# A change to a kernel

A Trainium2 kernel in raw Bass. Each change is traced through the code before it is run; then its result is given, and at the end why.

## The inputs

From the reference program:

~~~python
D_MODEL = 1024
BATCH = 1
SEQ = 2048
DEPTH = 1
DEC_BATCH = 8
DEC_SEQ = 8
PAST_LEN = 512
PAGE_SIZE = 128
D_ATTN = D_MODEL // 2
D_HGRN = D_MODEL - D_ATTN
D_MIX = D_ATTN + D_HGRN
A_HEADS = 4
A_DV = D_ATTN // A_HEADS
A_DQK = A_DV // 2
ROT_DIM = A_DQK // 4
ROPE_THETA = 500000.0
H_HEADS = 4
H_DK = D_HGRN // H_HEADS
H_DV = D_HGRN // H_HEADS
HGRN_CHUNK = 64
Q_BLOCK = 128
EPS = 1e-6
kernel_name = "hymba_diffattn_hgrn2_step"
_drawn_inputs = setup_inputs
def setup_inputs(seed: int = 0) -> dict:
    key = jax.random.key(seed)
    ks = jax.random.split(key, 20)
    n_pages = PAST_LEN // PAGE_SIZE
    n_used = DEC_BATCH * n_pages
    n_pool = n_used + max(1, n_used // 4)
    f32 = jnp.float32
    d_in = 2 * A_HEADS * 2 * A_DQK + A_HEADS * A_DV + D_ATTN + 2 * H_HEADS * H_DK + H_HEADS * H_DV + D_HGRN
    page_table = jax.random.permutation(ks[5], n_pool)[:n_used].reshape(DEC_BATCH, n_pages).astype(jnp.int32)
    return {
        "x_prompt": jax.random.normal(ks[0], (BATCH, SEQ, D_MODEL), f32),
        "x_sample": jax.random.normal(ks[1], (DEC_BATCH, DEC_SEQ, D_MODEL), f32),
        "cache_k": jax.random.normal(ks[2], (DEPTH, n_pool, PAGE_SIZE, A_HEADS, 2 * A_DQK), f32),
        "cache_v": jax.random.normal(ks[3], (DEPTH, n_pool, PAGE_SIZE, A_HEADS, A_DV), f32),
        "state_hgrn": 0.5 * jax.random.normal(ks[4], (DEPTH, DEC_BATCH, H_HEADS, H_DK, H_DV), f32),
        "page_table": page_table,
        "norm_g": 1.0 + 0.02 * jax.random.normal(ks[6], (DEPTH, D_MODEL), f32),
        "w_in": jax.random.normal(ks[7], (DEPTH, D_MODEL, d_in), f32) * D_MODEL ** -0.5,
        "q_norm_g": 1.0 + 0.02 * jax.random.normal(ks[8], (DEPTH, A_DQK), f32),
        "k_norm_g": 1.0 + 0.02 * jax.random.normal(ks[9], (DEPTH, A_DQK), f32),
        "lambda_q1": 0.1 * jax.random.normal(ks[10], (DEPTH, A_DQK), f32),
        "lambda_k1": 0.1 * jax.random.normal(ks[11], (DEPTH, A_DQK), f32),
        "lambda_q2": 0.1 * jax.random.normal(ks[12], (DEPTH, A_DQK), f32),
        "lambda_k2": 0.1 * jax.random.normal(ks[13], (DEPTH, A_DQK), f32),
        "subln_g": 1.0 + 0.02 * jax.random.normal(ks[14], (DEPTH, A_DV), f32),
        "hgrn_lb_logits": 0.1 * jax.random.normal(ks[15], (DEPTH + 1, H_HEADS * H_DK), f32),
        "hgrn_norm_g": 1.0 + 0.02 * jax.random.normal(ks[16], (DEPTH, H_DV), f32),
        "w_out": jax.random.normal(ks[17], (DEPTH, D_MIX, D_MODEL), f32) * D_MIX ** -0.5,
    }
def setup_inputs(seed=0):
    import zlib
    import numpy as np
    out = dict(_drawn_inputs(seed))
    spreads = {}
    factors = {'q_norm_g': 8.0,
     'lambda_q1': 200.0,
     'lambda_q2': 59.648,
     'subln_g': 138.518,
     'hgrn_norm_g': 103.83,
     'lambda_k2': 8.0}
    for name, (base, spread) in spreads.items():
        noise = np.random.default_rng([zlib.crc32(name.encode()), seed]).standard_normal(out[name].shape)
        drawn = base * np.exp(spread * noise) if base else spread * noise
        out[name] = __import__('jax').numpy.asarray(drawn.astype(out[name].dtype))
    for name, factor in factors.items():
        out[name] = (out[name] * factor).astype(out[name].dtype)
    return out
~~~

## The kernel

This version passes the check below. Parts that the changes do not touch are left out, as marked.

~~~python
from contextlib import ExitStack
import numpy as np
import concourse.bass as bass
from concourse import mybir
ALU = mybir.AluOpType
ACT = mybir.ActivationFunctionType
AX = mybir.AxisListType
F32 = mybir.dt.float32
F32R = mybir.dt.float32r
BF16 = mybir.dt.bfloat16
I32 = mybir.dt.int32
P = 128
# ... lines 13 to 16 left out
NP = SEQ // P
NT = NP + 1
GW = 512
NG = 8
H = 4
DQ = 64
DV = 128
# ... lines 24 to 51 left out
def after(eng, sem, count):
    if not isinstance(count, int) or count > 0:
        eng.wait_ge(sem, count)
# ... lines 55 to 81 left out
def level_views(ap, width):
    v = ap.rearrange("p (n two w) -> p n two w", two=2, w=width // 2)
    n = v.shape[1]
    ref = v[:, :, 0, width // 2 - 1:width // 2].broadcast_to([P, n, width // 2])
    return v[:, :, 0, :], v[:, :, 1, :], ref
def decay_differences(dve, b, lv, blocks, last, n0=0):
# ... lines 88 to 93 left out
    first = pair[:, :, 0:1].broadcast_to([P, pair.shape[1], 2])
# ... lines 95 to 98 left out
    end = run[:, :, last - 1:last].broadcast_to([P, run.shape[1], last])
# ... lines 100 to 108 left out
def leaf_products(dve, lv, q, k):
    n = q.shape[1]
    dve.tensor_tensor(lv[:, LEAF_Q:LEAF_QE + 1, :], lv[:, LEAF_Q:LEAF_QE + 1, :], q[:, None, :].broadcast_to([P, 2, n]), ALU.mult)
    return dve.tensor_tensor(lv[:, LEAF_K:LEAF_KD + 1, :], lv[:, LEAF_K:LEAF_KD + 1, :], k[:, None, :].broadcast_to([P, 2, n]), ALU.mult)
# ... lines 113 to 121 left out
def pass_projections(nc, io, keep, first):
    with ExitStack() as ctx:
        def sb(name, shape, dt=F32):
            return ctx.enter_context(nc.sbuf_tensor("h_" + name, shape, dt))
        def sem(name):
            return ctx.enter_context(nc.semaphore("h_" + name))
# ... lines 128 to 158 left out
        state = sb("state", [P, H, DV])
# ... lines 160 to 169 left out
        ng = sb("ng", [P, DV])
# ... lines 171 to 176 left out
        s = {n: sem(n) for n in (
# ... lines 178 to 183 left out
            "o_rs", "o_norm", "o_g", "o_out")}
        s["w_staged"] = [sem(f"w_staged{b}") for b in range(PIECES)]
        s["proj"] = [sem(f"proj{g}") for g in range(8)]
        for n in ("xs_load", "x2_store", "x2_load", "store_q"):
            s[n] = [sem(f"{n}{p}") for p in range(2)]
# ... lines 189 to 197 left out
        def _(sp):
# ... lines 199 to 243 left out
            def broadcast(name):
                return io[name].partition_broadcast(P).rearrange("p a b -> p (a b)")
# ... lines 246 to 270 left out
            sp.dma_start(ng[:, :], broadcast("hgrn_norm_g")).then_inc(s["consts"], 16)
# ... lines 272 to 313 left out
            def store(t):
                sp.wait_ge(s["o_out"], t + 1)
                sp.dma_start(io["mr_s"][t * P:(t + 1) * P, :], o_out).then_inc(s["store"], 16)
            for t in range(2, NT):
                again(t)
                if t >= 3:
                    store(t - 3)
            store(NP - 2)
# ... lines 322 to 333 left out
            store(NP - 1)
# ... lines 335 to 341 left out
        def _(pool):
            def scale_x(t):
                pool.wait_ge(s["xs_load"][t % 2], 16 * (t // 2 + 1))
                pool.tensor_tensor(xs[t % 2], xs[t % 2], wg[:, :, None].broadcast_to([P, KD, P]), ALU.mult).then_inc(s["x_scaled"], 1)
            def rotate(t):
                n, q = place[t], qk[:, t % 2]
                pool.wait_ge(s["qk_norm"], 2 * n + 2)
                pool.tensor_tensor(q.rearrange("p (a h) d -> p a h d", a=2), q.rearrange("p (a h) d -> p a h d", a=2),
                                   qkg[:, :, None, :].broadcast_to([P, 2, 8, DQ]), ALU.mult).then_inc(s["qk_g"], 1)
                pool.wait_ge(s["qk_g"], n + 1)
                tile = rope[:, t:t + 1, :]
                cc = tile[:, :, 0:2 * HALF].broadcast_to([P, 16, 2 * HALF])
                lo = tile[:, :, 2 * HALF:3 * HALF].broadcast_to([P, 16, HALF])
                hi = tile[:, :, 3 * HALF:4 * HALF].broadcast_to([P, 16, HALF])
# ... lines 356 to 382 left out
            def gated_at_the_end(t, pt):
                g3 = gate[:, pt].rearrange("p (h v) -> p h v", h=H)
                pool.wait_ge(s["gate"], t + 1)
                pool.tensor_tensor(g3, g3, ng[:, None, :].broadcast_to([P, H, DV]), ALU.mult).then_inc(s["o_g"], 1)
                pool.wait_ge(s["o_g"], t + 1)
                pool.wait_ge(s["o_norm"], t + 1)
                pool.tensor_tensor(o_out, o_out, gate[:, pt], ALU.mult).then_inc(s["o_out"], 1)
            def gated(t, pt):
                pool.wait_ge(s["o_norm"], t + 1)
                o3 = o_out.rearrange("p (h v) -> p h v", h=H)
                pool.tensor_tensor(o3, o3, ng[:, None, :].broadcast_to([P, H, DV]), ALU.mult).then_inc(s["o_g"], 1)
                pool.wait_ge(s["o_g"], t + 1)
# ... lines 395 to 402 left out
        def _(act):
# ... lines 404 to 560 left out
            def o_stats(t):
                act.wait_ge(s["av"], 4 * t + 4)
                after(act, s["store"], 16 * t)
                act.activation(o_out, ops.rearrange("p h v -> p (h v)"), ACT.Square).then_inc(s["o_sq"], 1)
                act.wait_ge(s["o_ss"], t + 1)
                act.activation(oss[:, 1], oss[:, 0], ACT.Sqrt, bias=eps[:, 0:1], scale=1.0 / DV).then_inc(s["o_root"], 1)
# ... lines 567 to 603 left out
        def _(dve):
# ... lines 605 to 632 left out
            def norm_qk(t):
# ... lines 634 to 640 left out
                for g in range(2):
                    dve.tensor_tensor(qk[:, p, 8 * g:8 * g + 8], bank[g + 4 * p].rearrange("p (a b) -> p a b", b=DQ),
                                      ss[:, 2, 8 * g:8 * g + 8, None].broadcast_to([P, 8, DQ]), ALU.mult).then_inc(s["qk_norm"], 1)
            def forget_and_map_constants():
# ... lines 645 to 647 left out
                dve.tensor_tensor(lbt[:, 3:5], lbt[:, 0:2], lbt[:, 2, None, :].broadcast_to([P, 2, H]), ALU.subtract).then_inc(s["lb"], 1)
# ... lines 649 to 657 left out
                dve.tensor_tensor(lbt[:, 3:5], lbt[:, 3:5], lbt[:, 5, None, :].broadcast_to([P, 2, H]), ALU.mult).then_inc(s["lb"], 1)
# ... lines 659 to 747 left out
            def o_norm(t):
                o3 = o_out.rearrange("p (h v) -> p h v", h=H)
                dve.wait_ge(s["o_sq"], t + 1)
                dve.tensor_reduce(oss[:, 0], o3, AX.X, ALU.add).then_inc(s["o_ss"], 1)
# ... lines 752 to 754 left out
                dve.tensor_tensor(o3, ops, oss[:, 2, :, None].broadcast_to([P, H, DV]), ALU.mult).then_inc(s["o_norm"], 1)
# ... lines 756 to 797 left out
        def _(pe):
# ... lines 799 to 880 left out
            def out_rows(t, pt, h):
# ... lines 882 to 886 left out
                pe.matmul(ops[:, h, :], att[:, h % 2], v_tok[:, pt, h * DV:(h + 1) * DV], start=True, stop=False)
# ... lines 888 to 895 left out
            def gains(t, pt):
                pe.wait_ge(s["kd_tok"], t + 1)
                pe.wait_ge(s["qT"], t + 2)
                for h in range(H):
                    mm = pe.matmul(tps[:, h, :], kd_tok[:, h * P:(h + 1) * P], v_tok[:, pt, h * DV:(h + 1) * DV],
# ... lines 901 to 940 left out
TILES = list(range(1, NP, 2)) + list(range(NP - 2, -1, -2))
def pass_attention(nc, io, keep, first, ahead):
    with ExitStack() as ctx:
        def sb(name, shape, dt=F32):
            return ctx.enter_context(nc.sbuf_tensor("p_" + name, shape, dt))
        def sem(name):
            return ctx.enter_context(nc.semaphore("p_" + name))
# ... lines 948 to 950 left out
        buf, landed = ahead
        K_hi, K_lo = (sb(n, [P, H, SEQ], F32R) for n in ("K_hi", "K_lo"))
        V = sb("V", [P, NP, H * DV])
        raw_rows, left = first
        qk_in = [raw_rows[:, r * GW:(r + 1) * GW] for r in range(3)] + [sb("qk_in", [P, GW])[:, :]]
        Q_hi = [sb(f"Q_hi{p}", [P, H, P], F32R) for p in range(2)]
        Q_lo = [sb(f"Q_lo{p}", [P, H, P], F32R) for p in range(2)]
        sc = [sb(f"scores{m}", [P, 4 - m, SEQ]) for m in range(2)]
        WT = sb("WT", [P, 2, 4, P])
        added = sb("added", [P, 5 * P])
        mx = sb("mx", [P, 2, 2, 4])
        nmx = sb("nmx", [P, 2, 2])
        ls = sb("ls", [P, 2, 2, H])
        rl = sb("rl", [P, H])
        coef = sb("coef", [P, H])
        r0 = sb("r0", [P, H])
        ob = sb("ob", [P, 2, H * DV])
        sps = [ps(f"sps{n}", [P, 512]) for n in range(4)]
        tps = [ps(f"tps{n}", [P, 4, P]) for n in range(2)]
        ops = [ps(f"ops{n}", [P, H, DV]) for n in range(2)]
        s = {n: sem(n) for n in ("v_load0", "v_load1", "v_load2", "v_load3", "mask_load", "zero", "hi",
# ... lines 972 to 978 stand in the diff
        place = {i: u for u, i in enumerate(TILES)}
        chunks = [[(c, min(512, (i + 1) * P - c)) for c in range(0, (i + 1) * P, 512)] for i in TILES]
        raw, tile_raw = [], {}
        for u, i in enumerate(TILES):
            new = [("k", t) for t in range(max((-1, *TILES[:u])) + 1, i + 1)] + [("q", i)]
            tile_raw[u] = range(len(raw), len(raw) + len(new))
            raw += new
        def prepared(n):
            u, h = divmod(n, H)
            return tile_raw[u + 1][h - 1:h] if h and u + 1 < NP else ()
        raw_use, first_sc, first_wt, n_use, n_wt = {}, {}, {}, 0, 0
        for r in tile_raw[0]:
            raw_use[r] = n_use
            n_use += 1
        for n in range(n_heads):
            u, h = divmod(n, H)
            for r in prepared(n):
                raw_use[r] = n_use
# ... lines 997 to 999 left out
            n_wt += len(chunks[u])
        first_wt[n_heads] = n_wt
        def n_chunks(n):
            return len(chunks[n // H]) if 0 <= n < n_heads else 0
        def width(n):
            return (TILES[n // H] + 1) * P
        def split_out(r):
            kind, t = raw[r]
            if kind == "k":
                return K_hi[:, :, t * P:(t + 1) * P], K_lo[:, :, t * P:(t + 1) * P]
            p = place[t] % 2
            return Q_hi[p][:, :, :], Q_lo[p][:, :, :]
        @block.sync
        def _(sp):
            def load(r):
                if r >= 4:
                    sp.wait_ge(s["sps_full"], raw_use[r - 4] + 1)
                kind, t = raw[r]
# ... lines 1018 to 1024 stand in the diff
            sp.wait_ge(s["left_tiles"], 16 * NP)
            sp.wait_ge(s["left_tail"], 96)
            sp.dma_start(added[:, 4 * P:5 * P], io["causal"]).then_inc(s["mask_load"], 16)
            load(3)
            load_v(0)
            def output_loads():
                for i in range(2):
                    sp.dma_start(buf["mr"][:, i], io["mr_s"][i * P:(i + 1) * P, :]).then_inc(landed["mr_load"][i], 16)
                    sp.dma_start(buf["ga"][:, i], io["ga_s"][i * P:(i + 1) * P, :]).then_inc(landed["ga_load"][i], 16)
                for n in range(4):
                    ks, cols = w_piece(n)
                    sp.dma_start(w_stage_of(buf["S"])[:, n], io["w_out"].rearrange("(k p) n -> p k n", p=P)[:, ks, cols])\
                      .then_inc(landed["w_load"][n], 16)
            at = 4
            for u in range(NP):
                if u == NP - 4:
                    output_loads()
                if 1 <= u < 4:
                    load_v(u)
                while at < len(raw) and at - 4 <= tile_raw[u][-1]:
                    load(at)
                    at += 1
# ... lines 1047 to 1054 stand in the diff
            pool.wait_ge(s["left_tail"], 96)
            pool.memset(added[:, 0:4 * P], 0.0).then_inc(s["zero"], 1)
        @block.scalar
        def _(act):
            def split_hi(r):
                k = raw_use[r]
                act.wait_ge(s["sps_full"], k + 1)
                kind, t = raw[r]
                if kind == "q" and place[t] >= 2:
                    act.wait_ge(s["sps_full"], first_sc[H * (place[t] - 1)])
                act.activation(split_out(r)[0], sps[k % 4][:, :].rearrange("p (h t) -> p h t", h=H), ACT.Copy).then_inc(s["hi"], 1)
            def exp_row(n, m):
                u, h = divmod(n, H)
                act.wait_ge(s["neg_max"], n + 1)
                row = sc[m][:, n % (4 - m), 0:width(n)]
                act.activation(row, row, ACT.Exp, bias=nmx[:, n % 2, m:m + 1],
                               accum_out=ls[:, u % 2, m, h:h + 1]).then_inc(s["exp"], 1)
            def weights_out(n, c):
# ... lines 1073 to 1095 left out
        def _(dve):
# ... lines 1097 to 1114 left out
                                                 ALU.add, ALU.max, mx[:, n % 2, m, c:c + 1]).then_inc(s["sps_read"], 1)
                dve.wait_ge(s["sps_read"], first_sc[n] + 2 * len(chunks[u]))
                if n >= 2:
                    dve.wait_ge(s["exp"], 2 * n - 2)
                dve.tensor_reduce(nmx[:, n % 2, :], mx[:, n % 2, :, 0:last + 1], AX.X, ALU.max, negate=True).then_inc(s["neg_max"], 1)
            def combine(n):
                u, h = divmod(n, H)
                dve.wait_ge(s["exp"], 2 * n + 2)
                dve.reciprocal(rl[:, h:h + 1], ls[:, u % 2, 1, h:h + 1]).then_inc(s["recip"], 1)
                dve.wait_ge(s["recip"], n + 1)
                dve.tensor_scalar(coef[:, h:h + 1], rl[:, h:h + 1], ls[:, u % 2, 0, h:h + 1], nlam[:, 0:1],
                                  ALU.mult, ALU.mult).then_inc(s["coef"], 1)
                w = width(n)
                dve.wait_ge(s["coef"], n + 1)
                dve.scalar_tensor_tensor(out=sc[0][:, n % 4, 0:w], in0=sc[1][:, n % 3, 0:w], scalar=coef[:, h:h + 1],
                                         in1=sc[0][:, n % 4, 0:w], op0=ALU.mult, op1=ALU.add).then_inc(s["weights"], 1)
            def out_rows(u):
                dve.reciprocal(r0[:, :], ls[:, u % 2, 0, :]).then_inc(s["r0"], 1)
# ... lines 1133 to 1139 stand in the diff
            for r in tile_raw[0]:
                split_lo(r)
            dve.wait_ge(s["mask_load"], 16)
            for n in range(n_heads + 4):
                if 2 <= n < n_heads + 2:
                    combine(n - 2)
                if n < n_heads:
                    for r in prepared(n):
                        split_lo(r)
                    rows(n)
                if n >= 4 and n % H == H - 1:
                    out_rows((n - 4) // H)
        @block.tensor
        def _(pe):
            def prep(r):
                k = raw_use[r]
                if r < 3:
                    pe.wait_ge(s["raw"], 48)
# ... lines 1158 to 1188 left out
            def values(n, c):
# ... lines 1190 to 1196 left out
                for b in range(w // P):
                    kb = c0 // P + b
                    mm = pe.matmul(ops[u % 2][:, h, :], WT[:, g % 2, b, :], V[:, kb, h * DV:(h + 1) * DV],
                                   start=(kb == 0), stop=(kb == TILES[u]))
# ... lines 1201 to 1227 left out
def pass_samples_output(nc, io, keep, ahead):
    with ExitStack() as ctx:
        def sb(name, shape, dt=F32):
            return ctx.enter_context(nc.sbuf_tensor("f_" + name, shape, dt))
        def sem(name):
            return ctx.enter_context(nc.semaphore("f_" + name))
# ... lines 1234 to 1257 left out
        part = sb("part", [P, 2, DV])
# ... lines 1259 to 1265 left out
        buf, landed = ahead
# ... lines 1267 to 1270 left out
        v_own = sb("v_own", [P, DEC_B, DV])
# ... lines 1272 to 1278 left out
        r_ng = sb("r_ng", [P, DV])
        o_in, ga, mr = sb("o_in", [P, 2, GW]), buf["ga"], buf["mr"]
# ... lines 1281 to 1283 left out
        ng = sb("ng", [P, 2, DV])
# ... lines 1285 to 1297 left out
        rps = ps("rps", [P, H, DV])
        ups = ps("ups", [P, 4, DV])
        s = {n: sem(n) for n in ("pages", "new", "consts", "zero", "sign", "new_ps", "Q", "K_new", "kc", "vc", "kT_ps", "kT", "scores",
                                 "row_max", "neg_max", "exp", "recip", "coef", "pT_ps", "pT", "outs", "part", "part_store", "w_hi", "w_lo",
                                 "lf_load", "qk_load", "load", "state_load", "eps", "cumsum", "diff", "decay", "ebc", "level_operands",
                                 "leaf_q", "leaf_k", "levels", "masked", "att", "kdT_ps", "kd_tok", "q_own", "v_own", "av", "gain_ps",
                                 "scaled", "state", "r_sq", "r_ss", "r_root", "r_rs", "r_norm", "r_g", "r_out", "r_store", "state_store",
                                 "ng", "ng_scaled", "o_sq", "o_ss", "o_root", "o_rs", "o_norm", "o_g", "gated", "mT_ps", "mT_hi",
                                 "mT_lo", "y_ps", "y", "maps", "sum", "sum_store")}
        s.update(landed)
        for n in ("o_load", "x_load", "store"):
            s[n] = [sem(f"{n}{p}") for p in range(2)]
        block = open_block(nc, ctx, s.values())
        @block.sync
        def _(sp):
            def load(dst, src, done):
                sp.dma_start(dst, src).then_inc(s[done], 16)
            def load_y(i, half=None):
                p, rows = i % 2, P if i < NP else NS
                r = slice(i * P, i * P + rows)
                if i >= 2:
                    sp.wait_ge(s["mT_ps"], 2 * i - 2)
                if i == NP:
                    sp.wait_ge(s["sum_store"], 16)
                    sp.wait_ge(s["r_store"], 16)
                if half != 1:
                    sp.dma_start(o_in[0:rows, p], io["o_s"][r, :]).then_inc(s["o_load"][p], 16)
                if half != 0:
                    sp.dma_start(mr[0:rows, p], io["mr_s"][r, :]).then_inc(s["mr_load"][p], 16)
                    if i >= 2:
                        sp.wait_ge(s["gated"], i - 1)
                    sp.dma_start(ga[0:rows, p], io["ga_s"][r, :]).then_inc(s["ga_load"][p], 16)
            def load_x(i):
                p, rows = i % 2, P if i < NP else NS
                if i >= 2:
                    sp.wait_ge(s["store"][p], 16 * (i // 2))
                sp.dma_start(xt[0:rows, p], io["x"][i * P:i * P + rows, :]).then_inc(s["x_load"][p], 16)
            def store_y(i):
                sp.wait_ge(s["y"], 2 * i + 2)
                if i < NP:
                    sp.dma_start(io["y_p"][i * P:(i + 1) * P, :], xt[:, i % 2]).then_inc(s["store"][i % 2], 16)
                else:
                    sp.dma_start(io["y_s"], xt[0:NS, i % 2]).then_inc(s["store"][i % 2], 16)
            def load_w(n):
                ks, cols = w_piece(n)
                if n >= 4:
                    sp.wait_ge(s["w_lo"], n - 3)
                sp.dma_start(w_stage[:, n % 4], io["w_out"].rearrange("(k p) n -> p k n", p=P)[:, ks, cols]).then_inc(s["w_load"][n % 4], 16)
            def page_rows(j, g):
                page = sp.value_load(pages[0:1, j * NPG + g:j * NPG + g + 1], min_val=0, max_val=N_POOL - 1)
                return bass.ds(page * PAGE, PAGE)
            def keys(j):
                if j >= 1:
                    sp.wait_ge(s["kT_ps"], 4 * j)
                for g in range(NPG):
                    sp.dma_start(kc[:, g], io["cache_k"][page_rows(j, g), :]).then_inc(s["kc"], 16)
            def vals(j):
                if j >= 1:
                    sp.wait_ge(s["outs"], j)
                for g in range(NPG):
                    sp.dma_start(vc[:, g], io["cache_v"][page_rows(j, g), :]).then_inc(s["vc"], 16)
                sp.dma_start(v_new[:, :], io["v_s"][j * DEC_T:(j + 1) * DEC_T, :]).then_inc(s["vc"], 16)
            def store_part(j):
                sp.wait_ge(s["part"], j + 1)
                sp.dma_start(io["part_s"][j], part[:, j % 2]).then_inc(s["part_store"], 16)
# ... lines 1363 to 1375 stand in the diff
            keys(0)
# ... lines 1377 to 1383 stand in the diff
            load(qT[:, :], io["hq_s"], "qk_load")
            load(kT[:, :], io["hk_s"], "qk_load")
            load(v_tok[:, :], io["hv_s"], "load")
            load(runs[:, :], io["runs"], "load")
            load(level[:, :, :], io["level_mask"][:, n0:n0 + 3], "load")
            load(gate[:, :], io["hg_s"], "load")
            load(r_ng[:, :], io["hgrn_norm_g"].partition_broadcast(P).rearrange("p a b -> p (a b)"), "load")
            load_y(3)
            for n in range(QUARTERS - 8):
                i, q = divmod(n, 8)
                j, r, h = sample_step(n)
                if q == 1 and i >= 1:
                    store_y(i - 1)
                if q == 4:
                    if i >= 1:
                        load_x(i + 1)
                    if 1 <= i and i + 3 < NP:
                        load_y(i + 3)
                if n in STATE_AT:
# ... lines 1403 to 1405 left out
                    load(S[:, :, a], io["state"][:, a].rearrange("b d v -> d b v"), "state_load")
# ... lines 1407 to 1415 left out
                        sp.wait_ge(s["part_store"], 16 * DEC_B)
                        for b in range(DEC_B):
                            for m in range(2):
                                src = io["part_s"][b].rearrange("(h x) v -> x h v", h=H)[m * DEC_T:(m + 1) * DEC_T]
                                sp.dma_start(maps[b * DEC_T:(b + 1) * DEC_T, m], src).then_inc(s["maps"], 16)
                if n == 8 * (NP - 3) - 1:
                    sp.wait_ge(s["r_out"], 1)
                    sp.dma_start(io["mr_s"][NP * P:NP * P + NS, :], o_rows[0:NS, :]).then_inc(s["r_store"], 16)
                    sp.wait_ge(s["sum"], 1)
                    sp.dma_start(io["o_s"][NP * P:NP * P + NS, :], maps[:, 0].rearrange("p h v -> p (h v)")).then_inc(s["sum_store"], 16)
                if n == 8 * (NP - 2) - 1:
                    load_y(NP)
            store_y(NP - 1)
            store_y(NP)
            sp.wait_ge(s["store"][0], 16 * (NP // 2 + 1))
            sp.wait_ge(s["store"][1], 16 * (NP // 2))
            sp.wait_ge(s["state_store"], 16 * H)
        @block.gpsimd
# ... lines 1434 to 1444 stand in the diff
                pool.wait_ge(s["decay"], 1)
                for slot, width in levels:
                    e_lo, e_up, _ = level_views(lv[:, slot - n0, :], width)
                    _, q_up, _ = level_views(qT[:, :], width)
                    k_lo, _, _ = level_views(kT[:, :], width)
                    pool.tensor_tensor(e_up, e_up, q_up, ALU.mult)
                    last = pool.tensor_tensor(e_lo, e_lo, k_lo, ALU.mult)
                last.then_inc(s["level_operands"], 1)
            def own_values(h):
                if h == 0:
                    pool.wait_ge(s["load"], 80)
                    pool.wait_ge(s["new_ps"], 2)
                else:
                    pool.wait_ge(s["gain_ps"], 2 * h)
                pool.tensor_tensor(v_own[:, :, :], v_tok[:, None, h * DV:(h + 1) * DV].broadcast_to([P, DEC_B, DV]),
                                   runs[:, :, None].broadcast_to([P, DEC_B, DV]), ALU.mult).then_inc(s["v_own"], 1)
            def state_gates():
                r3 = o_rows[:, :].rearrange("p (h v) -> p h v", h=H)
                pool.wait_ge(s["r_norm"], 1)
                pool.tensor_tensor(r3, r3, r_ng[:, None, :].broadcast_to([P, H, DV]), ALU.mult).then_inc(s["r_g"], 1)
                pool.wait_ge(s["r_g"], 1)
                pool.tensor_tensor(o_rows[:, :], o_rows[:, :], gate[:, :], ALU.mult).then_inc(s["r_out"], 1)
            pool.memset(Q[:, :, :, :], 0.0).then_inc(s["zero"], 1)
# ... lines 1468 to 1475 stand in the diff
                if q == 5 and i + 2 <= NP:
                    gates(i + 2)
                if n == 21:
                    level_operands()
                if r == 0 and 0 <= h < H:
                    own_values(h)
                if h == H and r == 8:
                    state_gates()
        @block.scalar
        def _(act):
            def squares(i):
                act.wait_ge(s["o_load"][i % 2], 16 * (i // 2 + 1))
                after(act, s["o_ss"], i)
                act.activation(sq[:, :], o_in[:, i % 2], ACT.Square).then_inc(s["o_sq"], 1)
                act.wait_ge(s["o_ss"], i + 1)
                after(act, s["o_rs"], i)
                act.activation(oss[:, 1], oss[:, 0], ACT.Sqrt, bias=eps[:, 0:1], scale=1.0 / DV).then_inc(s["o_root"], 1)
            def hi_part(i, b):
                act.wait_ge(s["mT_ps"], 2 * i + 2 - b)
                act.activation(mT_hi[i % 2][:, 4 * b:4 * b + 4, :], ytp[:, :, :], ACT.Copy).then_inc(s["mT_hi"], 1)
            def w_rounded(n):
                ks, cols = w_piece(n)
                act.wait_ge(s["w_load"][n % 4], 16 * (n // 4 + 1))
# ... lines 1499 to 1514 left out
                act.wait_ge(s["kdT_ps"], 1)
                act.activation(kd_tok[:, :], ups[:, :, :].rearrange("p h d -> p (h d)"), ACT.Copy).then_inc(s["kd_tok"], 1)
            def state_stats():
                act.wait_ge(s["av"], H)
                act.activation(o_rows[:, :], rps[:, :, :].rearrange("p h v -> p (h v)"), ACT.Square).then_inc(s["r_sq"], 1)
                act.wait_ge(s["r_ss"], 1)
                act.activation(r_oss[:, 1], r_oss[:, 0], ACT.Sqrt, bias=eps[:, 0:1], scale=1.0 / DV).then_inc(s["r_root"], 1)
            w_rounded(0)
            hi_part(0, 1)
            w_rounded(1)
            act.wait_ge(s["eps"], 1)
            squares(0)
            w_rounded(2)
            w_rounded(3)
            for n in range(QUARTERS - 8):
                i, q = divmod(n, 8)
                j, r, h = sample_step(n)
                if n < 4:
# ... lines 1533 to 1539 stand in the diff
                if q == (3 if i else 7):
# ... lines 1541 to 1547 stand in the diff
                if r == 4:
                    exp_row(j)
                if h == -1 and r == 10:
                    key_rows()
                if h == H and r == 5:
# ... lines 1553 to 1566 stand in the diff
                                  ALU.subtract).then_inc(s["mT_lo"], 1)
            def add_x(i, g):
                p = i % 2
                dve.wait_ge(s["x_load"][p], 16 * (i // 2 + 1))
                dve.wait_ge(s["y_ps"], 2 * i + g + 1)
                dve.tensor_tensor(xt[:, p, g * GW:(g + 1) * GW], yps[g][:, :], xt[:, p, g * GW:(g + 1) * GW], ALU.add).then_inc(s["y"], 1)
            def w_rest(n):
                ks, cols = w_piece(n)
                dve.wait_ge(s["w_hi"], n + 1)
                dve.tensor_tensor(w_lo[:, ks, cols], w_stage[:, n % 4], f32(w_hi[:, ks, cols]), ALU.subtract).then_inc(s["w_lo"], 1)
            def new_columns():
                dve.wait_ge(s["zero"], 2)
                dve.wait_ge(s["new_ps"], 1)
                for m in range(2):
                    rows = slice(m * DQ, (m + 1) * DQ)
                    for h in range(H):
                        last = dve.tensor_copy(Q[rows, :, h, m * DEC_T:(m + 1) * DEC_T],
                                               pps[rows, h, 0:NS].rearrange("p (b t) -> p b t", b=DEC_B))
# ... lines 1585 to 1629 left out
            def leaves():
                dve.wait_ge(s["qk_load"], 32)
                dve.wait_ge(s["decay"], 1)
                dve.tensor_tensor(lv[:, LEAF_Q - n0:LEAF_QE + 1 - n0, :], lv[:, LEAF_Q - n0:LEAF_QE + 1 - n0, :],
                                  qT[:, None, :].broadcast_to([P, 2, GW]), ALU.mult).then_inc(s["leaf_q"], 1)
                dve.tensor_tensor(lv[:, LEAF_K - n0:LEAF_KD + 1 - n0, :], lv[:, LEAF_K - n0:LEAF_KD + 1 - n0, :],
                                  kT[:, None, :].broadcast_to([P, 2, GW]), ALU.mult).then_inc(s["leaf_k"], 1)
                dve.wait_ge(s["leaf_q"], 1)
            def level_rows(h):
                dve.wait_ge(s["load"], 80)
# ... lines 1640 to 1645 left out
                dve.wait_ge(s["zero"], 3)
                after(dve, s["av"], h)
                dve.tensor_copy(q_diag, lv[:, LEAF_QE - n0, h * P:h * P + NS].rearrange("p (b t) -> p b t", b=DEC_B)).then_inc(s["q_own"], 1)
            def decayed_state(h):
                dve.wait_ge(s["ebc"], 1)
                dve.wait_ge(s["av"], h + 1)
                dve.tensor_tensor(S[:, :, h], S[:, :, h], ebc[:, h, :, None].broadcast_to([P, DEC_B, DV]), ALU.mult).then_inc(s["scaled"], 1)
            def add_gains(h, b):
                dve.wait_ge(s["scaled"], h + 1)
                dve.wait_ge(s["gain_ps"], 2 * h + b + 1)
                dve.tensor_tensor(S[:, 4 * b:4 * b + 4, h], S[:, 4 * b:4 * b + 4, h], ups[:, :, :], ALU.add).then_inc(s["state"], 1)
            def state_norm():
                dve.wait_ge(s["r_sq"], 1)
                dve.tensor_reduce(r_oss[:, 0], o_rows[:, :].rearrange("p (h v) -> p h v", h=H), AX.X, ALU.add).then_inc(s["r_ss"], 1)
                dve.wait_ge(s["r_root"], 1)
                dve.reciprocal(r_oss[:, 2], r_oss[:, 1]).then_inc(s["r_rs"], 1)
                dve.wait_ge(s["r_rs"], 1)
                dve.tensor_tensor(o_rows[:, :].rearrange("p (h v) -> p h v", h=H), rps[:, :, :],
# ... lines 1664 to 1675 stand in the diff
                j, r, h = sample_step(n)
                if n < 4:
# ... lines 1678 to 1684 stand in the diff
                if q == (1 if i else 5) and i < NP:
# ... lines 1686 to 1692 stand in the diff
                    map_signs()
                if n == 16:
                    decay_sums()
                if n == 18:
                    differences()
                if n == 23:
                    leaves()
                if r == 4:
                    row(j)
                if r == 7:
                    weights_out(j)
                if r == 9:
                    out_part(j)
                if 0 <= h < H:
                    if r == 1:
                        level_rows(h)
                        own_queries(h)
                    if r == 5:
# ... lines 1711 to 1721 left out
        def _(pe):
            def columns(i, b):
                p = i % 2
                if b == 1:
                    after(pe, s["mT_lo"], 2 * i)
                    pe.wait_ge(s["mr_load"][p], 16 * (i // 2 + 1))
# ... lines 1728 to 1730 left out
                src = (o_in, mr)[b]
# ... lines 1732 to 1786 left out
            def values(j):
                pe.wait_ge(s["pT"], 2 * j + 2)
                pe.wait_ge(s["vc"], 16 * (NPG + 1) * (j + 1))
                for g in range(NPG):
                    for h in range(H):
                        pe.matmul(ops[32 * h:32 * h + 32, :], PT[:, g, 32 * h:32 * h + 32], vc[:, g, h * DV:(h + 1) * DV],
                                  start=(g == 0), stop=False)
                for h in range(H):
                    mm = pe.matmul(ops[32 * h:32 * h + 32, :], PT[0:DEC_T, NPG, 32 * h:32 * h + 32], v_new[:, h * DV:(h + 1) * DV],
# ... lines 1796 to 1810 left out
                pe.matmul(ups[:, 2, :], lv[:, LEAF_K - n0, c], lv[:, LEAF_Q - n0, c], start=True, stop=True).then_inc(s["levels"], 1)
            def state_rows(h):
                pe.wait_ge(s["att"], h + 1)
                pe.wait_ge(s["q_own"], h + 1)
                pe.wait_ge(s["load"], 80)
                pe.wait_ge(s["state_load"], 16 * H)
                pe.matmul(rps[:, h, :], att[:, h, :], v_tok[:, h * DV:(h + 1) * DV], start=True, stop=False)
                for b in range(DEC_B):
                    mm = pe.matmul(rps[:, h, :], q_rows[:, b, :], S[:, b, h, :], start=False, stop=(b == DEC_B - 1))
                mm.then_inc(s["av"], 1)
            def gains(h, b):
                pe.wait_ge(s["v_own"], h + 1)
                pe.wait_ge(s["masked"], h + 1)
                after(pe, s["state"], 2 * h + b)
                pe.matmul(ups[:, :, :].rearrange("p b v -> p (b v)"), kd_tok[:, h * P:(h + 1) * P],
                          v_own[:, 4 * b:4 * b + 4, :].rearrange("p b v -> p (b v)"), start=True, stop=True).then_inc(s["gain_ps"], 1)
            columns(0, 1)
            for n in range(QUARTERS):
# ... lines 1829 to 1835 stand in the diff
                if q == (3 if i else 7) and i < NP:
                    columns(i + 1, 0)
                if 0 <= r < NPG:
                    key_columns(j, r)
                if r == 4:
                    scores(j)
                if r == 7:
                    weight_columns(j)
                if r == 9:
                    values(j)
                if n == START - 2:
                    new_columns()
                if h == -1 and r == 10:
                    decayed_keys()
                if 0 <= h < H:
                    if r == 1:
                        level_products(h)
                    if r == 5:
                        state_rows(h)
                    if r == 8:
                        gains(h, 0)
                    if r == 10:
                        gains(h, 1)
def build_program(nc, io):
    with ExitStack() as ctx:
        ident = ctx.enter_context(nc.sbuf_tensor("ident", [P, P], F32))
        rstd = ctx.enter_context(nc.sbuf_tensor("rstd", [P, 32], F32))
        nlam = ctx.enter_context(nc.sbuf_tensor("nlam", [P, 16], F32))
        keep = (ident, rstd, nlam)
        first = (ctx.enter_context(nc.sbuf_tensor("raw_rows", [P, 3 * GW], F32)),
                 {n: ctx.enter_context(nc.semaphore("left_" + n)) for n in ("raw", "store", "tail")})
        pass_projections(nc, io, keep, first)
# ... lines 1868 to 1874 stand in the diff
    inv = (np.float32(500000.0) ** (-np.arange(0, 2 * HALF, 2, dtype=np.float32) / np.float32(2 * HALF))).astype(np.float32)
    pos = np.concatenate([np.arange(SEQ), PAST + np.tile(np.arange(DEC_T), DEC_B), np.zeros(P - NS)]).astype(np.float32)
    ang = (pos[:, None] * inv[None, :]).astype(np.float32)
    c, n = np.cos(ang), np.sin(ang)
    table = np.concatenate([c, c, -n, n], axis=1).astype(np.float32)
    return np.ascontiguousarray(table.reshape(NT, P, 4 * HALF).transpose(1, 0, 2))
def shape_constants():
    t = np.arange(P)
    level = np.zeros((P, NL, P), np.float32)
    for n, w in enumerate(BLOCKS):
        same = (t[:, None] // w) == (t[None] // w)
        level[:, n] = same & (t[:, None] % w < w // 2) & (t[None] % w >= w // 2)
    level[:, NL - 1] = (t[:, None] // 2 == t[None] // 2) & (t[:, None] <= t[None])
    near = np.stack([level[b:b + BLK, FAR:, b:b + BLK] for b in range(0, P, BLK)]).reshape(P, NEAR, BLK)
    in_block = (t[:, None] // BLK == np.arange(P // BLK)[None]).astype(np.float32)
    causal = np.where(t[None] > t[:, None], NEG, 0.0).astype(np.float32)
    new_mask = np.where(np.arange(DEC_T)[None] > (t % DEC_T)[:, None], NEG, 0.0).astype(np.float32)
    is_map = np.stack([(t % 32) // DEC_T == 0, (t % 32) // DEC_T == 1], 1).astype(np.float32)
# ... lines 1893 to 1897 left out
_OUTS = {"y_p": (SEQ, D), "y_s": (NS, D), "k_p": (SEQ, GW), "v_p": (SEQ, GW), "s_p": (H, P, DV),
         "k_s": (NS, GW), "v_s": (NS, GW), "s_s": (DEC_B, H, P, DV)}
_SCRATCH = {"q_s": (NT * P, GW), "ga_s": (NT * P, GW), "o_s": (NT * P, GW), "mr_s": (NT * P, GW), "part_s": (DEC_B, P, DV),
            "hq_s": (P, GW), "hk_s": (P, GW), "hl_s": (P, GW), "hv_s": (P, GW), "hg_s": (P, GW),
            "xh_s": (NT, P, D), "xl_s": (NT, P, D)}
def kernel(**inputs):
# ... lines 1904 to 1906 left out
    arrays = {
# ... lines 1908 to 1912 left out
        "state": a["state_hgrn"].reshape(DEC_B, H, P, DV),
# ... lines 1914 to 1919 left out
    for name in ("q_norm_g", "k_norm_g", "lambda_q1", "lambda_k1", "lambda_q2", "lambda_k2", "subln_g", "hgrn_norm_g"):
# ... lines 1921 to 1923 left out
    io, fed = {}, {}
# ... lines 1925 to 1927 left out
        io[name] = nc.dram_tensor(f"in_{name}", v.shape, mybir.dt.from_np(v.dtype), kind="ExternalInput").ap()
    for name, shape in _OUTS.items():
        io[name] = nc.dram_tensor(f"out_{name}", shape, F32, kind="ExternalOutput").ap()
    for name, shape in _SCRATCH.items():
        io[name] = nc.dram_tensor(f"tmp_{name}", shape, F32, kind="Internal").ap()
# ... lines 1933 to 1935 left out
    return (o["y_p"].reshape(1, SEQ, D), o["y_s"].reshape(DEC_B, DEC_T, D),
            o["k_p"].reshape(1, 1, SEQ, H, P), o["v_p"].reshape(1, 1, SEQ, H, DV), o["s_p"].reshape(1, 1, H, P, DV),
            o["k_s"].reshape(1, DEC_B, DEC_T, H, P), o["v_s"].reshape(1, DEC_B, DEC_T, H, DV),
            o["s_s"].reshape(1, DEC_B, H, P, DV))
~~~

## The check

Each version is built for the chip and then run in the instruction-level simulator with its race detector on. The run must end, and the outputs must be finite and agree with the reference within bounds. A version can fail by a data race, a semaphore race, a deadlock, NaN or inf, wrong values, a read of memory that it has not written, or a refusal by the build. The simulator fills memory that was never written with NaN and refuses most reads of bytes that still belong to an earlier tile.

## Change 1, to the kernel above

~~~diff
--- before.py
+++ after.py
@@ -972,7 +972,6 @@
                                  "sps_full", "sps_read", "neg_max", "exp", "recip", "coef",
                                  "weights", "wT_ps", "wT", "out_ps", "r0", "out")}
         s["qk_load"] = [sem(f"qk_load{p}") for p in range(4)]
-        s["store"] = [sem(f"store{p}") for p in range(2)]
         s["raw"], s["left_tiles"], s["left_tail"] = left["raw"], left["store"], left["tail"]
         block = open_block(nc, ctx, s.values())
         n_heads = NP * H
@@ -1018,7 +1017,7 @@
                 sp.dma_start(qk_in[r % 4], io["k_p" if kind == "k" else "q_s"][t * P:(t + 1) * P, :]).then_inc(s["qk_load"][r % 4], 16)
             def store(u):
                 sp.wait_ge(s["out"], u + 1)
-                sp.dma_start(io["o_s"][TILES[u] * P:(TILES[u] + 1) * P, :], ob[:, u % 2]).then_inc(s["store"][u % 2], 16)
+                sp.dma_start(io["o_s"][TILES[u] * P:(TILES[u] + 1) * P, :], ob[:, u % 2]).then_inc(landed["o_store"][u % 2], 16)
             def load_v(q):
                 sp.dma_start(V[:, 4 * q:4 * q + 4, :], io["v_p"].rearrange("(b p) n -> p b n", p=P)[:, 4 * q:4 * q + 4, :])\
                   .then_inc(s[f"v_load{q}"], 16)
@@ -1047,8 +1046,6 @@
                 if u >= 1:
                     store(u - 1)
             store(NP - 1)
-            for p in range(2):
-                sp.wait_ge(s["store"][p], 16 * NP // 2)
         @block.gpsimd
         def _(pool):
             pool.wait_ge(s["left_tiles"], 16 * NP)
@@ -1133,7 +1130,7 @@
                 dve.wait_ge(s["r0"], u + 1)
                 dve.wait_ge(s["out_ps"], first_wt[H * (u + 1)])
                 if u >= 2:
-                    dve.wait_ge(s["store"][u % 2], 16 * (u // 2))
+                    dve.wait_ge(landed["o_store"][u % 2], 16 * (u // 2))
                 dve.tensor_tensor(ob[:, u % 2].rearrange("p (h v) -> p h v", h=H), ops[u % 2][:, :, :],
                                   r0[:, :, None].broadcast_to([P, H, DV]), ALU.mult).then_inc(s["out"], 1)
             dve.wait_ge(s["zero"], 1)
@@ -1363,13 +1360,17 @@
             def store_state(h):
                 sp.wait_ge(s["state"], 2 * h + 2)
                 sp.dma_start(io["s_s"][:, h].rearrange("b d v -> d b v"), S[:, :, h]).then_inc(s["state_store"], 16)
+            load(ng[:, 0], io["subln_g"].partition_broadcast(P).rearrange("p a b -> p (a b)"), "ng")
+            for p in range(2):
+                sp.wait_ge(s["o_store"][p], 16 * NP // 2)
             load_y(0, 0)
-            load(ng[:, 0], io["subln_g"].partition_broadcast(P).rearrange("p a b -> p (a b)"), "ng")
+            load_y(1, 0)
             load(pages[:, :], io["page_table"], "pages")
-            load_y(1, 0)
+            load_w(4)
             load_x(0)
-            for n in range(4, 8):
+            for n in range(5, 8):
                 load_w(n)
+            load_y(2)
             load(qk_new[:, 0], io["q_s"][NP * P:NP * P + NS, :], "new")
             load(qk_new[:, 1], io["k_s"], "new")
             sp.wait_ge(s["pages"], 16)
@@ -1377,7 +1378,6 @@
             load(mask[:, :], io["new_mask"], "consts")
             load(is_map[:, :], io["is_map"], "consts")
             load_x(1)
-            load_y(2)
             vals(0)
             load(lfT[:, :], io["hl_s"], "lf_load")
             load(go[:, :], io["run_go"], "lf_load")
@@ -1434,11 +1434,11 @@
         def _(pool):
             def gates(i):
                 p = i % 2
-                o3 = o_in[:, p].rearrange("p (h v) -> p h v", h=H)
+                g3 = ga[:, p].rearrange("p (h v) -> p h v", h=H)
+                pool.wait_ge(s["ga_load"][p], 16 * (i // 2 + 1))
+                pool.tensor_tensor(g3, g3, ng[:, 1, None, :].broadcast_to([P, H, DV]), ALU.mult).then_inc(s["o_g"], 1)
+                pool.wait_ge(s["o_g"], i + 1)
                 pool.wait_ge(s["o_norm"], i + 1)
-                pool.tensor_tensor(o3, o3, ng[:, 1, None, :].broadcast_to([P, H, DV]), ALU.mult).then_inc(s["o_g"], 1)
-                pool.wait_ge(s["o_g"], i + 1)
-                pool.wait_ge(s["ga_load"][p], 16 * (i // 2 + 1))
                 pool.tensor_tensor(o_in[:, p], o_in[:, p], ga[:, p], ALU.mult).then_inc(s["gated"], 1)
             def level_operands():
                 pool.wait_ge(s["qk_load"], 32)
@@ -1468,8 +1468,8 @@
             pool.memset(zero[:, :], 0.0).then_inc(s["zero"], 1)
             pool.wait_ge(s["ng_scaled"], 1)
             gates(0)
+            gates(1)
             pool.memset(q_own[:, :], 0.0).then_inc(s["zero"], 1)
-            gates(1)
             for n in range(QUARTERS - 8):
                 i, q = divmod(n, 8)
                 j, r, h = sample_step(n)
@@ -1533,7 +1533,7 @@
                     w_rounded(4 + n)
                 if n == 0:
                     hi_part(0, 0)
-                if n == 1:
+                if n == 2:
                     squares(1)
                 if q == (1 if i else 5):
                     hi_part(i + 1, 1)
@@ -1541,7 +1541,7 @@
                     hi_part(i + 1, 0)
                 if 0 <= r < NPG:
                     keys_out(j, r)
-                if q == 5 and i + 2 <= NP:
+                if q == (5 if i else 7) and i + 2 <= NP:
                     squares(i + 2)
                 if n == 18:
                     decays()
@@ -1553,14 +1553,18 @@
                     state_stats()
         @block.vector
         def _(dve):
-            def norm(i):
-                o3 = o_in[:, i % 2].rearrange("p (h v) -> p h v", h=H)
+            def norm_sums(i):
                 dve.wait_ge(s["o_sq"], i + 1)
                 dve.tensor_reduce(oss[:, 0], sq[:, :].rearrange("p (h v) -> p h v", h=H), AX.X, ALU.add).then_inc(s["o_ss"], 1)
+            def norm_rows(i):
+                o3 = o_in[:, i % 2].rearrange("p (h v) -> p h v", h=H)
                 dve.wait_ge(s["o_root"], i + 1)
                 dve.reciprocal(oss[:, 2], oss[:, 1]).then_inc(s["o_rs"], 1)
                 dve.wait_ge(s["o_rs"], i + 1)
                 dve.tensor_tensor(o3, o3, oss[:, 2, :, None].broadcast_to([P, H, DV]), ALU.mult).then_inc(s["o_norm"], 1)
+            def norm(i):
+                norm_sums(i)
+                norm_rows(i)
             def lo_part(i, b):
                 dve.wait_ge(s["mT_hi"], 2 * i + 2 - b)
                 dve.tensor_tensor(mT_lo[i % 2][:, 4 * b:4 * b + 4, :], ytp[:, :, :], f32(mT_hi[i % 2][:, 4 * b:4 * b + 4, :]),
@@ -1664,12 +1668,15 @@
                                   r_oss[:, 2, :, None].broadcast_to([P, H, DV]), ALU.mult).then_inc(s["r_norm"], 1)
             dve.memset(eps[:, :], EPS).then_inc(s["eps"], 1)
             w_rest(0)
+            for p in range(2):
+                dve.wait_ge(s["o_store"][p], 16 * NP // 2)
             lo_part(0, 1)
-            w_rest(1)
             dve.wait_ge(s["ng"], 16)
             dve.tensor_scalar(ng[:, 1], ng[:, 0], 1.0 - LAM_INIT, None, ALU.mult).then_inc(s["ng_scaled"], 1)
-            norm(0)
+            w_rest(1)
+            norm_sums(0)
             w_rest(2)
+            norm_rows(0)
             w_rest(3)
             for n in range(QUARTERS):
                 i, q = divmod(n, 8)
@@ -1678,7 +1685,7 @@
                     w_rest(4 + n)
                 if n == 0:
                     lo_part(0, 0)
-                if n == 1:
+                if n == 2:
                     norm(1)
                 if q == (3 if i else 5) or q == 7:
                     add_x(i, q // 7)
@@ -1686,7 +1693,7 @@
                     lo_part(i + 1, 1)
                 if q == (3 if i else 7) and i < NP:
                     lo_part(i + 1, 0)
-                if q == 5 and i + 2 <= NP:
+                if q == (5 if i else 7) and i + 2 <= NP:
                     norm(i + 2)
                 if n == START - 2:
                     new_columns()
@@ -1829,7 +1836,7 @@
                 i, q = divmod(n, 8)
                 j, r, h = sample_step(n)
                 quarter(i, q)
-                if n == 3:
+                if n == 2:
                     columns(0, 0)
                 if q == (1 if i else 5) and i < NP:
                     columns(i + 1, 1)
@@ -1868,7 +1875,7 @@
         ahead = ({n: ctx.enter_context(nc.sbuf_tensor("ahead_" + n, shape, F32))
                   for n, shape in (("mr", [P, 2, GW]), ("ga", [P, 2, GW]), ("S", [P, DEC_B, H, DV]))},
                  {n: [ctx.enter_context(nc.semaphore(f"ahead_{n}{p}")) for p in range(m)]
-                  for n, m in (("mr_load", 2), ("ga_load", 2), ("w_load", 4))})
+                  for n, m in (("mr_load", 2), ("ga_load", 2), ("w_load", 4), ("o_store", 2))})
         pass_attention(nc, io, keep, first, ahead)
         pass_samples_output(nc, io, keep, ahead)
 def rotary_table():
~~~

### Trace

**Step 1. Hunks in order.**
1. Attention: `s["store"]`, two semaphores of that pass, goes away.
2. `store(u)` increments `landed["o_store"][u % 2]`.
3. The attention pass no longer waits for its last stores at its end.
4. DVE `out_rows` waits on `o_store` before rewriting `ob[:, u % 2]`.
5. Last pass, SP: `ng` is loaded first, then waits for `o_store`; `load_y(1, 0)`, `load_w(4)` and `load_y(2)` move up.
6. The old `load_y(2)` is removed.
7. `gates` multiplies `ga` by `ng[:, 1]` first, then `o_in` by `ga`.
8. Pool: `gates(1)` goes before the `q_own` memset.
9. Act: `squares(1)` at n=2, `squares(2)` at n=7.
10. DVE: `norm` is split in two.
11. DVE: `o_store` waits added, the start reordered, `norm(1)` at n=2, `norm(2)` at n=7.
12. PE: `columns(0, 0)` at n=2.
13. `build_program`: `o_store`, two semaphores, in `ahead`.

**Step 2. The `o_store` counts.** NP is 16. Stores u=0..15 add 16 each, eight per parity, so each semaphore ends at 128. `16 * NP // 2` is 128. In attention, at u=2 DVE waits for 16, at u=14 for 112. Can a later store fill that count? `store(14)` waits `s["out"]` at 15, which follows the wait at u=14 on DVE, so at that wait only stores 0 to 12 of that parity can have counted. The value 112 means that all seven have fully landed. At u=15 the same holds for the odd one. This closes.

**Step 3. The name and the lifetime.** `s.update(landed)` runs before `open_block` in the last pass, so `s["o_store"]` is the list from `ahead`. Could `open_block` clear it at its start? Its body is left out. But `mr_load`, `ga_load` and `w_load` take the same route: they are incremented in attention through `landed` and waited on later at totals that include those first 16. A clear at the start would lose those counts, so `o_store` rides on the same survival. The last pass grows by two semaphores; the printed names come to under the 256 on the core, of which some are reserved.

**Step 4. DRAM `o_s`.** Writers are the attention stores; readers are `load_y(0, 0)` and later. SP waits for both parities at 128 before `load_y(0, 0)`. By the Trainium skill's DMA page, a full increment means that the data has landed, and one queue by itself does not order a DMA that reads what an earlier DMA wrote. The wait supplies the order, and later loads follow it on SP. The row block NP is written by `sum_store`, and `load_y(NP)` waits for that.

**Step 5. SBUF bytes of `ob`.** The stores at u=14 and 15 may still read `ob` when the last pass begins, and by then the attention pass's tensors are released. Which writes come before a wait? They are: the DMA into `ng[:, 0]`, the `eps` memset, `w_rest(0)` into `w_lo`, Act's `w_rounded(0)`, `w_rounded(1)` and `hi_part(0, 1)` into `w_hi` and `mT_hi`, and Pool's memsets of `Q` and `zero`. In attention, `ob` lies after K (64 KiB), V (32), `qk_in` (2), Q (8), scores (56), WT (4), `added` (2.5) and small tiles: about 169 to 173 KiB past the base shared by both passes. A tile of the last pass at that depth would have to be among its last ones. The sizes and order of most of them stand in left-out lines, so no overlap can be shown. DVE waits on `o_store` before `lo_part(0, 1)`, and every SP load but `ng` comes after SP's wait. This stays the open exposure.

**Step 6. Start of the last pass, by hand.**
- Act: `w_rounded(0)` needs `w_load[0]`, from attention. `hi_part(0, 1)` needs `mT_ps` 1, from PE `columns(0, 1)`, which needs `mr_load[0]` at 16. Then `w_rounded(1)`, and `squares(0)` after `eps` and `o_load[0]` at 16.
- DVE: `eps`, `w_rest(0)`, `o_store`, `lo_part(0, 1)`, `ng` at 16, `ng_scaled`, `w_rest(1)` (`w_hi` 2), `norm_sums(0)` (`o_sq` 1).
- Act's Sqrt waits `o_ss` 1, given by `norm_sums(0)`; then `w_rounded(2)`.
- DVE: `w_rest(2)` (`w_hi` 3), `norm_rows(0)` (`o_root` 1), `w_rest(3)`.

Does DVE at `w_rest(2)` need something that Act issues after waiting for `norm_rows(0)`? `squares(0)` waits `after(act, s["o_rs"], 0)`, which is no wait. No cycle.
SP: `load_w(4)` waits `w_lo` 1, `load_w(5)` to `load_w(7)` wait 2 to 4, all reached above without a load that SP issues later.

**Step 7. `load_y(2)` moved up.** It waits `mT_ps` 2 and, for `ga`, `gated` 1. `mT_ps` 2 comes from PE `columns(0, 0)` at n=2, behind quarters 0 to 2. Formerly quarter 3 preceded it as well, while Act sat in `hi_part(0, 0)` at n=0 with only pieces up to 4 rounded; fewer quarters in front cannot need a later piece. `gated` 1 comes from `gates(0)`: `ga_load[0]` at 16 from attention, `o_norm` 1 from step 6.
Can PE wait before n=2 for a load that SP now issues after `load_y(2)`? `qk_new` is such a load; PE's `new_columns` is at START - 2. A cycle needs START - 2 below 2. At n=2 itself `columns(0, 0)` stands ahead of `new_columns`. START's value is left out. The schedule gives room: `decay_sums` is at 16, and key work starts around START. Nothing printed puts it under 4.

**Step 8. `norm(1)` and `gates(1)`.** Act: n=0 `w_rounded(4)`, `hi_part(0, 0)`; n=1 `w_rounded(5)`; n=2 `w_rounded(6)`, `squares(1)`. DVE: n=0 `w_rest(4)`, `lo_part(0, 0)`; n=1 `w_rest(5)`; n=2 `w_rest(6)`, `norm(1)`. The orders agree. `squares(1)` needs `o_load[1]` at 16, which is loaded second. Pool blocks in `gates(1)` until `o_norm` 2; the third `zero` increment then comes later. Its printed waiter is `own_queries` at `zero` 3, with h at least 0, far past n=2; `new_columns` needs only 2. No cycle.

**Step 9. `squares(2)` at n=7.** `squares(2)` needs `o_load[0]` at 32, from `load_y(2)`. Act at n=7: `hi_part(1, 0)`, `squares(2)`; DVE: `add_x(0, 1)`, `lo_part(1, 0)`, `norm(2)`. Pool's `gates(2)` at n=5 simply waits for `o_norm` 3. `columns(2, 0)` is at n=11, and `gated` 3 is available by then. Middle trip i=8: `squares(10)` at q=5, `gates(10)` at q=5. Last: i=14 gives index 16 on all three.
`sq`, `oss[:, 0]` and `oss[:, 1]` are still fenced: `squares` waits `o_ss` at i and `o_rs` at i, and `norm_sums(1)` follows `norm_rows(0)`, which waited for Sqrt 0.

**Step 10. `gates` in place on `ga`.** Does Pool write `ga` while a DMA does? It waits `ga_load[p]` at `16 * (i // 2 + 1)` first; the next load into that slot waits `gated` at i - 1, given by `gates(i - 2)`. The product is `o_norm * ga * ng`, the same up to rounding. The self-wait on `o_g` also covers Pool's read after write. For i=16 only 64 rows load, and rows 64 to 127 hold finite old values. All operands are in SBUF, which GpSimd may read.

**Step 11. Forecast.** Counts and queue orders close. What remains is an early write on bytes of `ob` (step 5), and START (step 7), both in left-out lines. The riskiest new access is the read of `o_s` with the store wait moved between passes; it is closed by `sp.wait_ge(s["o_store"][p], 16 * NP // 2)`. A pass is expected; a race on `ob`'s bytes is the likeliest alternative.

Verdict before the run: it passes the check (chance of passing: 77 in 100).

### Result

The version passed the check.

## Why change 1 passed

A near version deadlocked:

~~~text
DeadlockException: Deadlock detected!
simulate(): machine quiescent with 37 timeline(s) still parked — deadlock:
  core 0 I-16034: parked on SemWait { wait: SyncWait { sync_type: semaphore, id: 156, ant_name: Some("f_mT_ps"), wait_mode: sem_ge_imm, wait_value: Some(4), wait_reg: None }, receive_overhead_ns: 0 }
  core 0 I-17153: parked on SemWait { wait: SyncWait { sync_type: semaphore, id: 159, ant_name: Some("f_o_norm"), wait_mode: sem_ge_imm, wait_value: Some(2), wait_reg: None }, receive_overhead_ns: 35 }
[cut]
~~~

From that version to this one:

~~~diff
--- before.py
+++ after.py
@@ -1534,5 +1534,5 @@
                 if n == 0:
                     hi_part(0, 0)
-                if n == 1:
+                if n == 2:
                     squares(1)
                 if q == (1 if i else 5):
~~~

The place that could most easily break is the handshake for tile 1 between Act and DVE at the start of the last pass. `squares(1)` holds Act at `act.wait_ge(s["o_ss"], i + 1)`, value 2, until DVE runs `norm_sums(1)`. DVE reaches it in `norm(1)` at n=2, behind `w_rest(6)`, which waits `dve.wait_ge(s["w_hi"], n + 1)`, value 7. The seventh `w_hi` comes from Act's `w_rounded(6)`, also at n=2. With `if n == 2:` before `squares(1)`, Act issues `w_rounded(6)` first, so DVE passes and supplies `o_ss`.

The near version has `if n == 1:`. Act then stops inside `squares(1)` before `w_rounded(6)`, and DVE stops at `w_rest(6)` before `norm(1)`: a cycle. The message shows its followers. `f_o_norm` at 2 is Pool's `gates(1)`, starved of `norm_rows(1)`. `f_mT_ps` at 4 is likely SP's `load_y(3)`, since Act's `hi_part(1, 0)` lies beyond the blocked point. The two printed waits are not the cycle itself; the rest is cut.

The rule comes from the code: each in-order queue must issue the increment before it blocks on a wait that depends on that increment. Before the change `squares(1)` and `norm(1)` both stood at n=1, needing only `w_hi` 6.

The trace in hindsight. The forecast was right. Step 8 decided it: it listed Act's `w_rounded(6)`, `squares(1)` against DVE's `w_rest(6)`, `norm(1)`, and found "The orders agree", though without spelling out the `o_ss` 2 and `w_hi` 7 waits that make the order matter. Steps 3, 5 and 7 rested on left-out lines: the body of `open_block`, the placement of the last pass's tiles against `ob`, and START with the body of `quarter`. Step 8 also placed `own_queries` late without the body of `sample_step`. The pass settles these for the simulator's run: no race on `ob`'s bytes, no lost count and no cycle was reported. It settles nothing about the chip.

To carry over. When a handshaking pair such as `squares` and `norm` is moved within unrolled per-engine loops, check that no other wait in front of one side needs work queued behind the other; here moving both sides to the same trip met that.
